# A change to a kernel

A Trainium2 kernel in Tile. Each change is traced through the code before it is run; then its result is given, and at the end why.

## The inputs

From the reference program:

~~~python
D_MODEL = 1024
BATCH = 1
SEQ = 2048
DEPTH = 1
A_HEADS = 8
A_HEAD_DIM = 64
A_WIDTH = A_HEADS * A_HEAD_DIM
DILATED_PATTERNS = ((128, 1), (512, 4), (2048, 16))
BLOCK = 128
B_HEADS = 8
B_NOPE_DIM = 64
B_ROPE_DIM = 32
B_V_DIM = 64
B_WIDTH = B_HEADS * B_V_DIM
Q_LORA_RANK = 256
KV_LORA_RANK = 128
ROPE_THETA = 10000.0
MIX_WIDTH = A_WIDTH + B_WIDTH
IN_SPLITS = (A_WIDTH, A_WIDTH, A_WIDTH, A_WIDTH, Q_LORA_RANK, KV_LORA_RANK, B_ROPE_DIM, B_WIDTH)
IN_WIDTH = A_WIDTH * 4 + Q_LORA_RANK + KV_LORA_RANK + B_ROPE_DIM + B_WIDTH
LN_EPS = 1e-5
RMS_EPS = 1e-6
DEEPNORM_ALPHA = (2 * DEPTH) ** 0.25
DEEPNORM_BETA = (8 * DEPTH) ** -0.25
kernel_name = "hybrid_dilated_mla_deepnorm"
_drawn_inputs = setup_inputs
def setup_inputs(seed: int = 0) -> dict:
    key = jax.random.key(seed)
    ks = jax.random.split(key, 9)
    f32 = jnp.float32
    x = jax.random.normal(ks[0], (BATCH, SEQ, D_MODEL), f32)
    w_in = jax.random.normal(ks[1], (D_MODEL, IN_WIDTH), f32) * D_MODEL ** -0.5
    q_norm_g = 1.0 + 0.02 * jax.random.normal(ks[2], (Q_LORA_RANK,), f32)
    w_uq = jax.random.normal(ks[3], (Q_LORA_RANK, B_HEADS * (B_NOPE_DIM + B_ROPE_DIM)), f32) * Q_LORA_RANK ** -0.5
    kv_norm_g = 1.0 + 0.02 * jax.random.normal(ks[4], (KV_LORA_RANK,), f32)
    w_ukv = jax.random.normal(ks[5], (KV_LORA_RANK, B_HEADS * (B_NOPE_DIM + B_V_DIM)), f32) * KV_LORA_RANK ** -0.5
    w_o = jax.random.normal(ks[6], (MIX_WIDTH, D_MODEL), f32) * (MIX_WIDTH ** -0.5) * DEEPNORM_BETA
    ln_g = 1.0 + 0.02 * jax.random.normal(ks[7], (D_MODEL,), f32)
    ln_b = 0.02 * jax.random.normal(ks[8], (D_MODEL,), f32)
    return {"x": x, "w_in": w_in, "q_norm_g": q_norm_g, "w_uq": w_uq, "kv_norm_g": kv_norm_g,
            "w_ukv": w_ukv, "w_o": w_o, "ln_g": ln_g, "ln_b": ln_b}
def setup_inputs(seed=0):
    import zlib
    import numpy as np
    out = dict(_drawn_inputs(seed))
    spreads = {}
    factors = {'q_norm_g': 8.0, 'w_uq': 2.702, 'kv_norm_g': 8.0, 'ln_g': 2.862, 'ln_b': 2.991}
    for name, (base, spread) in spreads.items():
        noise = np.random.default_rng([zlib.crc32(name.encode()), seed]).standard_normal(out[name].shape)
        drawn = base * np.exp(spread * noise) if base else spread * noise
        out[name] = __import__('jax').numpy.asarray(drawn.astype(out[name].dtype))
    for name, factor in factors.items():
        out[name] = (out[name] * factor).astype(out[name].dtype)
    return out
~~~

## The kernel

This version passes the check below. Parts that the changes do not touch are left out, as marked.

~~~python
from collections import deque
from contextlib import ExitStack
import numpy as np
import concourse.bass as bass
import concourse.tile as tile
from concourse import mybir
F32 = mybir.dt.float32
F32R = mybir.dt.float32r
BF16 = mybir.dt.bfloat16
AF = mybir.ActivationFunctionType
ALU = mybir.AluOpType
AX = mybir.AxisListType
PSUM = bass.MemoryType.PSUM
DRAM = bass.MemoryType.DRAM
P = 128
S = 2048
D = 1024
KT = D // P
NC = 4
CH = S // NC
NB = S // P
HEADS = 8
PAIRS = HEADS // 2
NEG = -1.0e30
LN_EPS = 1e-5
RMS_EPS = 1e-6
HOLD = 13
UQE = 20
SCB = 3
GFIRST = 4
GPAUSE = 5
LEAD = 42
TA = 0.22
TB = 0.28
TC = 0.22
TD = 0.25
K1T = (1.0, 6, 6.0)
WOT = (16, 18.5, 21, 26, 25, 28)
MARG = 2.5
MARGL = 0.0
MXT = 3
SPL = 8
D1 = 1.5
D2 = 1
D3 = 1.5
D4 = 1
LEVELS = 4
NL = 2**LEVELS - 1
EX = 3 + NL
UADD = 2
LAG = 1
XSB = 2
WARM = 12
GB = 2
GW = 9
RB = 2
HB = 2
# ... lines 58 to 64 stand in the diff
T2 = 0.4
G2 = 1
AI = 13
AD = lambda kb, h, i: kb % 3 == 1 or i >= AI
WSD = 0b0000
WSV = lambda g: WSD >> g & 1
MSV = lambda g: False
EPD = 1
EPL = 1
WP = 0
WL = 2
OB = 2
EB = 5
EX2 = 2
LSB = 1
LEAD4 = 98
ALPHA = 2.0 ** 0.25
SCALE_B = 96.0 ** -0.5
INV_FREQ = [
    "0x1.0000000000000p+0", "0x1.1feb340000000p-1", "0x1.43d1360000000p-2", "0x1.6c310e0000000p-3",
    "0x1.99999a0000000p-4", "0x1.ccab860000000p-5", "0x1.030dc40000000p-5", "0x1.235a720000000p-6",
    "0x1.47ae140000000p-7", "0x1.7089380000000p-8", "0x1.9e7c6e0000000p-9", "0x1.d22a500000000p-10",
    "0x1.0624de0000000p-10", "0x1.26d42c0000000p-11", "0x1.4b96be0000000p-12", "0x1.74eea60000000p-13",
]
MT = {"cq": (0, 1), "ckv": (2,), "ak": (3, 4, 5, 6), "aq": (7, 8, 9, 10), "ag": (11, 12, 13, 14), "bg": (15, 16, 17, 18)}
NMT = 19
def f32(ap):
    return ap.bitcast(F32)
def dma(eng, out, in_):
    out, in_ = (f32(t) if t.dtype == F32R else t for t in (out, in_))
    eng.dma_start(out=out, in_=in_)
def strip(ap):
    return ap.rearrange("p (r i) -> p i r", r=16)
def flat(ap):
    return ap
def nat(ap):
    return ap.rearrange("p (i r) -> p i r", r=16)
# ... lines 102 to 118 left out
class Order:
# ... lines 120 to 125 left out
    def _pin(self, ins):
        if self.prev is not None:
            self.tc.add_manual_dep(
                ins.ins, self.prev.name,
                mybir.DependencyInfo(mybir.DependencyClass.NoSync, mybir.DependencyReason.DATA), reason="order")
# ... lines 131 to 135 left out
    def plan(self, work, span):
        self.flush()
        self.side = deque(work)
        self.every = span / max(1, len(work))
        self.debt = 0.0
# ... lines 141 to 148 left out
class InOrder:
    def __init__(self, tc, engine):
        self.tc, self.engine, self.prev = tc, engine, None
    def __getattr__(self, name):
        def call(*args, **kwargs):
            ins = getattr(self.engine, name)(*args, **kwargs)
            if self.prev is not None:
                self.tc.add_manual_dep(
                    ins.ins, self.prev.name,
                    mybir.DependencyInfo(mybir.DependencyClass.NoSync, mybir.DependencyReason.DATA), reason="order")
            self.prev = ins.ins
            return ins
        return call
def body(ctx, tc, a, out):
    nc = tc.nc
    pe, act = Order(tc), InOrder(tc, nc.scalar)
# ... lines 165 to 174 left out
    av = scratch("av", [PAIRS, S, P])
# ... lines 176 to 180 left out
    mdr = scratch("mdr", [PAIRS, 3, 2, S])
    sums = scratch("sums", [2 * PAIRS * NC, 2, CH])
# ... lines 183 to 207 left out
    def load_pair(p, sync=nc.sync, room=None):
# ... lines 209 to 232 left out
        def order(h, x, i, copy):
# ... lines 234 to 238 left out
            copy(t.rearrange("p (b j) -> p b j", j=P)[:, b], k)
        n = ("x0", "k0", "q0", "x1", "k1", "q1", "vb", "vc", "va")
        return d, dict(zip(n, [lambda h=h, f=f: f(h) for h in range(2) for f in (xx, ky, qy)] + [vb, vc, va]), order=order)
    with ExitStack() as p1:
# ... lines 243 to 257 left out
        def load_w(j, pool=None, tags=("wh", "wl"), parts=1):
# ... lines 259 to 262 left out
            for i in range(parts):
# ... lines 264 to 266 left out
                nc.scalar.copy(h[:, ks], t[:, ks])
# ... lines 268 to 274 left out
        def spill(st, o, hi_d, lo_d, scale=1.0):
# ... lines 276 to 278 left out
            nc.vector.scalar_tensor_tensor(out=l, in0=o, scalar=scale, in1=f32(h), op0=ALU.mult, op1=ALU.subtract)
            dma(nc.sync, out=hi_d, in_=h)
            dma(nc.sync, out=lo_d, in_=l)
        def spill_rough(st, o, dst):
            b = st.tile([P, CH], BF16, tag="rough", name="rough", bufs=RB)
            act.copy(b, o)
            dma(nc.sync, out=dst, in_=b)
# ... lines 286 to 289 left out
        def spill_q(st, o, i, cols):
# ... lines 291 to 293 left out
            nc.scalar.copy(strip(h), nat(o))
            nc.vector.tensor_sub(strip(l), nat(o), strip(f32(h)))
# ... lines 296 to 307 left out
        with ExitStack() as p1a:
            sm = p1a.enter_context(tc.tile_pool(name="sm", bufs=1))
            st = p1a.enter_context(tc.tile_pool(name="sta", bufs=3))
            def load_x(c):
# ... lines 312 to 318 left out
                def split(k):
                    t = st[k - k % 2][:, k % 2, :]
                    act.copy(xh(c, k), t)
                    eng = nc.vector if c == 0 or k == 7 or (c == 1 and k % 2) else nc.gpsimd
                    eng.tensor_sub(xl(c, k), t, f32(xh(c, k)))
# ... lines 324 to 330 left out
            def split_w3(j, k):
                h, l = (t[:, k : k + 2] for t in w3[j])
                t = wraw[j // 2][:, j % 2, k : k + 2]
                act.copy(h, t)
# ... lines 335 to 337 left out
            loads, splits = load_x(0)
            o3 = [mm() for _ in range(3)]
            for k in range(0, KT, 2):
                load_w3(0, k)
                loads[k // 2]()
# ... lines 343 to 352 left out
            for c in range(NC):
                cols = slice(c * CH, (c + 1) * CH)
                if c == 0:
                    loads, splits = load_x(1)
                    for k in range(4):
                        loads[k]()
# ... lines 359 to 363 left out
                    pe.plan(splits[SPL:] + more[:2] + rest[:2] + more[2:3] + rest[2:4] + more[3:] + rest[4:], 3 * 24 - 2)
                if c == 2:
                    loads, splits = load_x(3)
                    pe.plan(loads[:2] + splits[:2] + loads[2:3] + splits[2:4] + loads[3:] + splits[4:], 3 * 24 - 2)
                for j in range(3):
# ... lines 369 to 376 left out
                    def square_sum(j=j, cols=cols, v=v, q=q):
                        for x in range(4):
                            pe.matmul(v[32 * x : 32 * x + 32], ones, q[:, x * P : (x + 1) * P], start=(j != 1), stop=(j != 0))
                        if j:
                            t = sm.tile([P, P], F32, tag="ssq", name="ssq")
                            act.copy(t, v)
# ... lines 383 to 392 left out
        def inverse_roots():
            v = krp.tile([P, 2, NB], F32, name="msq")
            dma(nc.sync, out=v, in_=ssq.rearrange("a (p n) -> p a n", n=NB))
            for i, width in enumerate((256, 128)):
                nc.vector.tensor_scalar(out=v[:, i], in0=v[:, i], scalar1=1.0 / width, scalar2=RMS_EPS,
                                        op0=ALU.mult, op1=ALU.add)
            r = krp.tile([P, 2, NB], F32, name="rrt")
            act.activation(r, v, AF.Sqrt)
            nc.vector.reciprocal(r, r)
            for f in (r, r):
                nc.vector.tensor_mul(v, v, f)
            nc.vector.tensor_scalar(out=v, in0=v, scalar1=-0.5, scalar2=1.5, op0=ALU.mult, op1=ALU.add)
# ... lines 405 to 407 left out
        with ExitStack() as p1v:
            vp = p1v.enter_context(tc.tile_pool(name="vp", bufs=1))
            st = p1v.enter_context(tc.tile_pool(name="stv", bufs=1))
            wvs = []
            for hf in range(2):
                cs = slice(0, 256) if hf == 0 else slice(256, 544)
                w = cs.stop - cs.start
                wv = [vp.tile([P, KT, w], F32R, name=f"{t}{hf}") for t in ("vh", "vl")]
                for k in range(0, KT, 2):
                    t = wp.tile([P, KT * P], F32, tag="ws", name="wu")
                    tv = t[:, 0 : 2 * w].rearrange("p (k n) -> p k n", k=2)
                    dma(nc.sync, out=tv, in_=a["wv"][:, k : k + 2, cs])
                    nc.scalar.copy(wv[0][:, k : k + 2, :], tv)
# ... lines 421 to 424 left out
            for hf in range(2):
# ... lines 426 to 428 left out
                for n in range(NB):
# ... lines 430 to 436 left out
                    if hf:
                        nc.scalar.copy(kr[:, n, :], o[:, 256:288])
                    dma(nc.sync, out=av[2 * hf : 2 * hf + 2, n * P : (n + 1) * P].rearrange("a s d -> s a d"),
                        in_=v[:, 0:256].rearrange("p (a d) -> p a d", a=2))
        def load_up(pool, name, cols):
            h = pool.tile([P, cols], F32R, name=name + "h")
            l = pool.tile([P, cols], F32R, name=name + "l")
            for s in range(0, cols, 512):
                t = wp.tile([P, KT * P], F32, tag="ws", name="wu")
                dma(nc.sync, out=t[:, 0:512], in_=a[name][:, s : s + 512])
                nc.scalar.copy(h[:, s : s + 512], t[:, 0:512])
# ... lines 448 to 456 left out
        with ExitStack() as p1k:
            up = p1k.enter_context(tc.tile_pool(name="upk", bufs=1))
            st = p1k.enter_context(tc.tile_pool(name="stk", bufs=3))
# ... lines 460 to 471 left out
            def ukv(c):
# ... lines 473 to 498 left out
                def rot():
# ... lines 500 to 504 left out
                    act.copy(h, o[0:32, :])
# ... lines 506 to 510 left out
            items = []
            work[0][0]()
            for c in range(NC):
                items += work[c][1][:2] + ([work[c + 1][0]] if c + 1 < NC else []) + work[c][1][2:]
            pe.plan(items, 8 * 24 - 6)
# ... lines 516 to 521 left out
        with ExitStack() as p1q:
            up = p1q.enter_context(tc.tile_pool(name="upq", bufs=1))
            st = p1q.enter_context(tc.tile_pool(name="stq", bufs=2))
# ... lines 525 to 559 left out
            for i in range(4):
# ... lines 561 to 565 left out
                if i == 1:
                    work = [uq(c) for c in range(NC)]
                    items = []
                    work[0][0]()
                    for c in range(NC):
                        items += work[c][1][:3] + ([work[c + 1][0]] if c + 1 < NC else []) + work[c][1][3:]
                    pe.plan(items, 3 * 4 * 24 - UQE)
# ... lines 573 to 575 left out
        with ExitStack() as p1g:
# ... lines 577 to 585 left out
            def guard(p):
                todo, tiles = [], []
                def load():
                    kh = gp.tile([P, S], BF16, tag="kh", name="kh", bufs=GB)
                    qh = qz[p % 2]
                    for cs in (slice(0, S // 2), slice(S // 2, S)):
                        dma(nc.sync, out=kh[:, cs], in_=dx[0, 0, p * P : (p + 1) * P, cs])
                        for h in range(2):
                            rows = slice(64 * h, 64 * h + 64)
                            dma(nc.sync, out=qh[rows, h, cs], in_=aqn[(2 * p + h) * 64 : (2 * p + h + 1) * 64, cs])
                        if p == 0:
                            es = slice(0, 6) if cs.start == 0 else slice(6, 12)
                            dma(nc.sync, out=bias[:, es], in_=a["bias"][:, es])
                    tiles.extend((kh, qh, gp.tile([P, 3, 32], F32, tag="m", name="m", bufs=2)))
                    fill(*tiles)
                def fill(kh, qh, m):
# ... lines 602 to 613 left out
                def block(g):
                    o = ps.tile([P, 512], F32, tag="nm", name="mx", bufs=2)
                    for i, (q, k, n, e, dst) in enumerate(todo[g : g + 2]):
                        pe.matmul(o[:, i * 256 : i * 256 + n], q, k, start=True, stop=True)
                    for i, (q, k, n, e, dst) in enumerate(todo[g : g + 2]):
                        oi = o[:, i * 256 : i * 256 + n]
                        nc.vector.tensor_tensor_reduce(
                            out=oi, in0=oi, in1=bias[:, e, 256 - n : 256], scale=1.0,
                            scalar=-3.0e38, op0=ALU.add, op1=ALU.max, accum_out=dst[:, 0:1])
                def last():
# ... lines 624 to 630 left out
                    dst = mdr[p, 0].rearrange("h (c r b i) -> b (h c) r i", c=4, r=16, b=4)
                    for b in range(4):
                        dma(nc.sync, out=dst[b], in_=t[b * 8 : b * 8 + 8, 0, :].rearrange("p (r i) -> p r i", i=8))
                    dst = mdr[p, 1].rearrange("h (c u v i) -> v (h c) u i", c=4, u=4, v=4)
                    for v in range(4):
                        dma(nc.sync, out=dst[v], in_=t[v * 8 : v * 8 + 8, 1, :].rearrange("p (u i) -> p u i", u=4))
                    dst = mdr[p, 2].rearrange("h (c r i) -> h r c i", c=4, r=16)
                    for h in range(2):
                        dma(nc.sync, out=dst[h], in_=t[h * 16 : h * 16 + 16, 2, :].rearrange("p (c i) -> p c i", c=4))
                    u = gp.tile([32, 3, P], F32, tag="mu", name="mu")
# ... lines 641 to 650 left out
            for i, (dst, n) in enumerate(((dke, EX), (dqe[:, 0 : EX - 1], EX - 1))):
                dst = dst.rearrange("h r s -> h (r s)").rearrange("h (p j) -> h p j", p=16)
                extras += [(i, dst, lo, min(CH, n * P - lo)) for lo in range(0, n * P, CH)]
            def extra(i, dst, lo, n):
                af = gp.tile([P, CH], F32, tag="v", name="af", bufs=3)
                dma(nc.sync, out=af[:, 0:n], in_=a["ali"][i, :, lo : lo + n])
                ar = gp.tile([P, CH], F32R, tag="v", name="ar", bufs=3)
                nc.scalar.copy(ar[:, 0:n], af[:, 0:n])
                dma(nc.sync, out=dst[:, :, lo : lo + n], in_=ar[:, 0:n])
            first, loads = load_pair(0)
            gates = MT["ag"] + MT["bg"]
            w = {0: gate_w}
            seq = [(i, c) for i in range(6) for c in range(NC)]
            seq += [(i, c) for c in range(NC) for i in (6, 7)]
            for n, (i, c) in enumerate(seq):
                if n % 4 == 0 and n < 28:
                    w[n // 4 + 1] = load_w(gates[n // 4 + 1])
                if n == 0:
                    work = [guard(p) for p in range(PAIRS)]
                    work[0][0]()
                    dma(nc.sync, out=perm, in_=a["perm"])
                if n == 12:
                    for dst, src, w_ in ((msk[:, 0:512], a["mst"][:, 0:512], 512), (msk[:, 512:640], a["mst"][:, 512:640], 128),
                                         (mxb[:, 384:512], a["mxm"], 128)):
                        t = gp.tile([P, CH], F32, tag="v", name="mst", bufs=3)
                        dma(nc.sync, out=t[:, 0:w_], in_=src)
                        nc.gpsimd.tensor_copy(dst, t[:, 0:w_])
                if n == GFIRST:
                    items = []
                    for p, (_, blocks, (last, write)) in enumerate(work):
                        items += blocks + ([work[p + 1][0]] if p + 1 < PAIRS else []) + [pause] * 3 + [last]
                        items += [pause] * GPAUSE
                        if p:
# ... lines 684 to 690 stand in the diff
                if n == 30:
                    gl = big([P, 2, CH], F32, "gl")
                g = gp.tile([P, CH], F32, tag="v", name="g", bufs=3) if n < 30 else gl[:, n - 30, :]
                (act if n == 31 else nc.scalar).activation(g, o, AF.Silu)
                dma(nc.sync, out=gat[i * P : (i + 1) * P, c * CH : (c + 1) * CH], in_=g)
                for k in {25: ("k0", "k1", "x0"), 27: ("q0", "x1", "q1"), 29: ("vb", "vc")}.get(n, ()):
                    loads[k]()
                if n >= 28:
                    x, h = ((1, 0), (1, 1), (2, 0), (2, 1))[n - 28]
                    for i in range(4):
                        loads["order"](h, x, i, nc.scalar.copy if i % 2 else nc.gpsimd.tensor_copy)
# ... lines 702 to 708 stand in the diff
        more = big([P, 2, 2, 512], F32, "more") if EX2 else None
        turn = [0]
        def exps(extra=False):
            turn[0] += 1
            i = turn[0] % (EB + EX2)
            return more[:, i] if extra and i < EX2 else ep.tile([P, 2, 512], F32, tag="e", name="e", bufs=EB)
        def spsum():
            return ps.tile([P, 512], F32, tag="s", name="s", bufs=4)
        def xpsum(name):
            return ps.tile([P, 512], F32, tag="x", name=name, bufs=4 - OB)
        due = []
        def later(units, f):
            due.append([units, f])
        def go_on(w):
            for d in due:
                d[0] -= w
            for d in [d for d in due if d[0] <= 0]:
                due.remove(d)
                d[1]()
        held = []
        def chain(stream, g, three=False):
            stream = list(stream)
            for n in range(0, len(stream), g):
                two = stream[n : n + g]
                for s_, r_, w in two:
                    s_(w)
                    go_on(w)
                left = sum(w for _, _, w in two) * (1 - (TA + TB + TC if three else 2 * T2))
                k = max(0, len(held) - (0 if three else LAG))
                for i in range(k):
                    held.pop(0)()
                    pe.tick(left * (1 - TD if i else TD) if k == 2 and three else left / k)
                if not k:
# ... lines 742 to 753 left out
        def pv(o, vt, items, es, first, last):
            for i, (of, blk, lo, hi) in enumerate(items):
                for h in range(2):
                    pe.matmul(of(o[64 * h : 64 * h + 64, :]), vt[:, blk, 64 * h : 64 * h + 64], es[h][:, lo:hi],
                              start=(first and i == 0), stop=(last and i == len(items) - 1))
        def divide(acc, cols, y, view, i, then):
# ... lines 760 to 764 left out
            act.copy(t, l[:, 0:256])
            u = ep.tile([P, 8], F32, tag="u", name="u", bufs=2)
            dma(act, out=u, in_=t.rearrange("(x p) n -> x p n", x=4)[:, 0])
            r = ep.tile([P, 512], F32, tag="r", name="r", bufs=2)
            def invert():
                dve.reciprocal(u, u)
                dma(sp, out=sums[i].rearrange("h (p j) -> (h p) j", j=8), in_=u)
                later(D2, spread)
            def spread():
                for h in range(2):
                    dma(sp, out=r[64 * h : 64 * h + 64], in_=sums[i, h].partition_broadcast(64))
                later(D3, finish)
            def finish():
                dve.tensor_mul(view(y), view(y), r if view is flat else strip(r))
                later(D4, then)
            later(D1, invert)
        def attend(p, d):
            acc, osum = [], []
            late = lambda which: p < PAIRS - 1 or which > 0
            def scores(h, e, which, blocks, first):
                n = sum(w for _, _, w in blocks)
                s = spsum()
                if not late(which):
                    pe.matmul(s[:, 0:n], identb, msk[:, 0:n], start=True, stop=False)
                x = 0 if which == 2 and h and first else which
                for y, kq in enumerate("XY"):
                    kt_, qt = (d["X", h][:, 0], d["X", h][:, 1]) if kq == "X" else (d["KY", h, x if y else 0], d["QY", h])
                    off = 0
                    for i, (kf, qf, w) in enumerate(blocks):
                        pe.matmul(s[:, off : off + w], kf[y if x else 0](kt_), qf(qt), start=bool(late(which) and kq == "X" and i == 0),
                                  stop=(kq == "Y" and i == len(blocks) - 1))
                        off += w
                act.activation(e[:, h, 0:n], s[:, 0:n], AF.Exp, scale=0.125)
            def strike(e, which, n):
                pat = (((1, 16), (16, 8)), ((1, 4), (4, 32)), ((1, 128),))[which]
                for first, sign in ((0, 1), (1, -1)) if which < 2 else ((0, 1),):
# ... lines 801 to 807 stand in the diff
            def unit(specs, finish, more=None):
                es, box, first = [], [], not stream
                def s_(i, w):
                    which, blocks = specs[i][:2]
                    e = exps(True)
                    for h in range(2):
                        scores(h, e, which, blocks, first)
                        pe.tick(w * T2)
                    if late(which):
                        strike(e, which, sum(w_ for _, _, w_ in blocks))
                    es.append([e[:, h] for h in range(2)])
                def r_(i):
                    if i == 0:
                        box.append(ps.tile([P, 512], F32, tag="o", name="o", bufs=OB))
                    pv(box[0], d[specs[i][3]], specs[i][2], es[i], i == 0, i == len(specs) - 1)
                    if more and i == 0:
                        pv(box[0], d[specs[0][3]], [more], over[0], False, False)
                    if i == len(specs) - 1:
                        finish(box[0], es)
                for i in range(len(specs)):
                    stream.append((lambda w, i=i: s_(i, w), lambda i=i: r_(i), 1.0))
            for v in range(4):
                t1 = (1, [(K2(0, v), Q2(0, v, 2), 256), (K2(2, v), Q2(2, v, 2), 256)],
                      [(cut(0, 256), v, 0, 256), (cut(256, 512), 8 + v, 256, 512)], "vb")
                t2 = (1, [(K2(1, v), Q2(1, v, 2), 256), (K2(3, v), Q2(3, v, 1), 128)],
                      [(cut(128, 384), 4 + v, 0, 256), (cut(384, 512), 12 + v, 256, 384)], "vb")
                t3 = (2, [(K3(4 * u + v), Q3(4 * u + v), 128) for u in range(4)],
                      [((lambda o_, u=u: o_.rearrange("p (c u i) -> p u c i", c=4, u=4)[:, u]), 4 * u + v,
                        u * 128, (u + 1) * 128) for u in range(4)], "vc")
                def finish(o, es, v=v):
                    if v == 0:
                        acc.extend(ep.tile([P, S], F32, tag="acc", name="acc", bufs=2) for _ in range(2))
                        osum.extend(ep.tile([P, 512], F32, tag="osum", name="osum", bufs=5) for _ in range(4))
                    for h in range(2):
# ... lines 842 to 854 stand in the diff
                n = 4 * c
                t1 = (0, [(K1(n), Q1(n, 2), 256), (K1(n + 2), Q1(n + 2, 2), 256)],
                      [(cut(0, 256), n, 0, 256), (cut(256, 512), n + 2, 256, 512)], "va")
                w = 256 if c < 3 else 128
                t2 = (0, [(K1(n + 1), Q1(n + 1, 2), 256), (K1(n + 3), Q1(n + 3, w // P), w)],
                      [(cut(128, 384), n + 1, 0, 256), (cut(384, 512), n + 3, 256, 384)], "va")
                def finish(o, es, c=c):
# ... lines 862 to 868 stand in the diff
                            x2 = over[0][h].rearrange("p (b r i) -> p b r i", b=4, r=16)
# ... lines 870 to 883 stand in the diff
        def load_k2(p, h):
            t = big([P, S], F32R, "k2")
            ks[p, 2, h] = t
            for x in range(2):
                dma(sp, out=t[32 * x : 32 * x + 32, :], in_=krh)
            dma(sp, out=t[64:128, :], in_=bkh[(2 * p + h) * 64 : (2 * p + h + 1) * 64])
        def load_k1(p, h):
            t = big([P, S], F32R, "k1")
            ks[p, 1, h] = t
            for x, src in enumerate((bkl, bkh)):
                dma(sp, out=t[64 * x : 64 * x + 64, :], in_=src[(2 * p + h) * 64 : (2 * p + h + 1) * 64])
        def load_v(p):
            t = big([P, NB, P], F32, "vl")
            ks[p, "v"] = t
            dma(sp, out=t, in_=bv.rearrange("(n p) d -> p n d", p=P)[:, :, p * P : (p + 1) * P])
        def load_k3():
            t = big([P, S], F32R, "k3")
            ks[3] = t
            for h in range(2):
                dma(sp, out=t[64 * h : 64 * h + 32, :], in_=krl)
                dma(sp, out=t[64 * h + 32 : 64 * h + 33, :], in_=dke[0, 1:2, :])
        quarters = []
        def quarter():
            if not quarters:
                quarters.extend((ep.tile([P, 4, CH], F32R, tag="va", name="q3", bufs=2), 0))
            quarters[1] += 1
            return quarters[0][:, quarters[1] % 4, :]
        def load_q(p, Q):
            cols = slice(Q * CH, (Q + 1) * CH)
            t = big([P, 4, CH], F32R, "ql")
            q3 = quarter()
            for hs, r, src, n in ((slice(2, 4), 0, brh, 32), (slice(2, 4), 32, brl, 32), (slice(2, 4), 64, bqh, 64),
                                  (slice(0, 2), 0, bqh, 64), (slice(0, 2), 64, bql, 64)):
# ... lines 917 to 920 left out
        steps = [(p, Q) for p in range(PAIRS) for Q in reversed(range(NC))]
        ks, qs = {}, {}
        def guard3(i):
# ... lines 924 to 928 left out
            def one(h, j, kc):
# ... lines 930 to 934 left out
                dst = m[:, h * 4 + j, kc : kc + 1]
                if kc < Q:
                    dve.tensor_reduce(out=dst, in_=o, op=ALU.max, axis=AX.X)
                else:
                    dve.tensor_tensor_reduce(
                        out=o[:, 0:n], in0=o[:, 0:n], in1=mxb[:, 512 - n : 512], scale=1.0, scalar=-3.0e38,
                        op0=ALU.add, op1=ALU.max, accum_out=dst)
# ... lines 942 to 955 left out
        def attend3(i):
# ... lines 957 to 960 left out
            acc = [ep.tile([P, CH], F32, tag="osum", name="ac", bufs=5) for h in range(2)]
# ... lines 962 to 964 left out
            def span(kb):
                j = max(0, kb - 4 * Q)
                return j * 128, 512 - j * 128
            def s_(kb, w):
                lo, n = span(kb)
                kc = slice(kb * P, (kb + 1) * P)
                ss = [spsum() for h in range(2)]
                for h in range(2):
                    s = ss[h]
                    pe.matmul(s[:, 0:n], k1[h][:, kc], q1[h][:, lo:512], start=True, stop=False)
                    pe.matmul(s[:, 0:n], k2[h][:, kc], q2[h][:, lo:512], start=False, stop=False)
                    if h == 0:
                        pe.tick(w * TA)
                    if h:
                        pe.tick(w * TB)
                for h in range(2):
                    b = 64 * h
                    pe.matmul(ss[h][:, 0:n], k3[b : b + 33, kc], q3[b : b + 33, lo:512], start=False, stop=True)
                pe.tick(w * TC)
                pair = exps()
                for h in range(2):
                    e = pair[:, h]
                    if kb >= 4 * Q:
                        dve.tensor_add(ss[h][:, 0:128], ss[h][:, 0:128], msk[:, 512:640])
                    act.activation(e[:, 0:n], ss[h][:, 0:n], AF.Exp, scale=SCALE_B)
                    tiles[kb].append(e)
            def r_(kb):
                lo, n = span(kb)
                if kb == 0:
                    box.append(ps.tile([P, 512], F32, tag="o", name="o3", bufs=OB))
                o = box[0]
                es = tiles[kb]
                for h in range(2):
# ... lines 998 to 1004 stand in the diff
                        eng.tensor_add(acc[h][:, lo:512], tiles[0][h][:, lo:512], es[h][:, 0:n])
                    elif kb:
                        eng.tensor_add(acc[h][:, lo:512], acc[h][:, lo:512], es[h][:, 0:n])
                if kb == last:
                    later(EPD, epilogue)
            def epilogue():
                cols = slice(Q * CH, (Q + 1) * CH)
                rows = slice(512 + p * P, 512 + (p + 1) * P)
                g = ep.tile([P, 512], F32, tag="g", name="g3", bufs=3)
                dma(sp, out=g, in_=gat[rows, cols])
                dve.tensor_mul(g, box[0], g)
                later(EPL, lambda: divide(acc, slice(0, CH), g, flat, (PAIRS + p) * NC + Q,
                                          lambda: dma(sp, out=mixd[rows, cols], in_=g)))
            return [(lambda w, kb=kb: s_(kb, w), lambda kb=kb: r_(kb), span(kb)[1] / 512) for kb in range(last + 1)]
        weight = [4 * Q + 2.5 for _, Q in steps]
        total = sum(weight)
        work, lasts = deque(), []
        for i, (p, Q) in enumerate(steps):
            load, units, last = guard3(i)
            head = [load if i else (lambda: None)]
            if not i:
                load0 = load
            if Q == NC - 1 and p:
                head = [lambda p=p: load_k2(p, 0), lambda p=p: load_k2(p, 1), load]
            for n, f in enumerate(head):
                work.insert(max(0, len(work) - 9 + 2 * n), f)
            work.extend(units[:3])
            if i:
                work.append(hold)
            work.extend(units[3:])
            hold = last
            lasts.append(last)
        work.append(hold)
        count = len(work)
        points = [(0, LEAD)] + [(sum(weight[:i]) - MARG, work.index(l) + 1) for i, l in enumerate(lasts)]
        points[-1] = (points[-1][0] - MARGL, points[-1][1])
        points[1] = (0, max(LEAD, points[1][1]))
        points = points[1:]
        hull = [points[0]]
        while hull[-1] != points[-1]:
            x, y = hull[-1]
            hull.append(max((q for q in points if q[0] > x), key=lambda q: ((q[1] - y) / (q[0] - x), q[0])))
        points = hull
        done = 0
        def ahead(units):
            nonlocal done
            n = max(0, int(np.interp(units, *zip(*points))) - done)
            done += n
            return [work.popleft() for _ in range(n)]
        def room():
            return ep.tile([P, NB, P], F32, tag="va", name="va", bufs=2)
        cur, loads = load_pair(0, sp, room)
        cur.update(first)
        later(2, loads["va"])
        for p in range(PAIRS):
            stream = attend(p, cur)
            if p + 1 < PAIRS:
                cur, loads = load_pair(p + 1, sp, room)
                for k, t in LT.items():
# ... lines 1064 to 1070 stand in the diff
                                      lambda: load_k1(0, 0), lambda: load_k1(0, 1), lambda: load_v(0), load0)):
                    later(t, f)
                chain(stream[:HOLD], G2)
                pe.plan(ahead(0), len(stream) - HOLD)
                chain(stream[HOLD:], G2)
        wo = [[], []]
        order = [6, 7, 4, 5, 2, 3, 0, 1]
        def load_wo(g):
            for hl in range(2):
                wo[hl].append(big([P, 2, D], F32R, "wo"))
            t = ep.tile([P, 2, D], F32, tag="acc", name="wos", bufs=2)
            dma(sp, out=t, in_=a["wo"][:, 2 * g : 2 * g + 2, :])
# ... lines 1083 to 1089 stand in the diff
            t = ep.tile([P, KT, 256], F32, tag="va", name="mf", bufs=2) if g == order[0] else big([P, KT, 256], F32, "mf")
            dma(sp, out=t, in_=mixd.rearrange("(k p) s -> p k s", p=P)[:, :, g * 256 : (g + 1) * 256])
            h = big([P, KT, 256], F32R, "mh")
# ... lines 1093 to 1099 stand in the diff
        def load_rows(n):
            t = (big([P, 2, D], F32, "xz") if n % 2 else ep.tile([P, 2, D], F32, tag="acc", name="xz", bufs=2))
            dma(sp, out=t[:, 0, :], in_=a["x"][n * P : (n + 1) * P, :])
            return t
        units = 0
        for i, (p, Q) in enumerate(steps):
            units += weight[i]
            pe.plan(ahead(units), weight[i] - (SPL2 if i == len(steps) - 2 else SPI))
            if Q == NC - 2 and p + 1 < PAIRS:
                for t, f in zip(K1T, (lambda p=p: load_k1(p + 1, 0), lambda p=p: load_k1(p + 1, 1), lambda p=p: load_v(p + 1))):
                    later(t, f)
            if i == len(steps) - 4:
                mix = []
                for t, f in zip(WOT, [lambda g=g: load_wo(g) for g in range(4)] + [
                        lambda: mix.append(load_mix(order[0])), lambda: mix.append(load_rows(2 * order[0]))]):
                    later(t, f)
            chain(attend3(i), 2, True)
        finish()
        ln = ep.tile([P, 2, D], F32, tag="va", name="ln", bufs=2)
        lng, lnb = ln[:, 0, :], ln[:, 1, :]
        for t, n in ((lng, "lng"), (lnb, "lnb")):
# ... lines 1121 to 1150 stand in the diff
            for b in range(2):
                n = 2 * g + b
                t = xz
                if b == 0 or i < 7:
                    xz = load_rows(n + 1 if b == 0 else 2 * order[i + 1])
                if b == 0 and i < 7:
                    cur = load_mix(order[i + 1])
                blk = slice(b * P, (b + 1) * P)
                end = i == 7 and b == 1
                stt = ep.tile([P, 4, 6], F32, tag="st", name="st4", bufs=2)
                parts = [(x, x + 256) for x in range(0, D, 256)] if end else [(0, CH), (CH, D)]
                for x, (lo, hi) in enumerate(parts):
                    fs = slice(lo, hi)
# ... lines 1164 to 1172 stand in the diff
    f = np.float32
    inv = np.array([float.fromhex(v) for v in INV_FREQ], dtype=f)
    ang = (np.arange(S, dtype=f)[:, None] * inv[None, :]).astype(np.float64)
    cos, sin = np.cos(ang).astype(f), np.sin(ang).astype(f)
    cos = np.concatenate([cos, cos], 1)
    sin = np.concatenate([-sin, sin], 1)
    order = np.arange(S).reshape(4, 32, 16).transpose(0, 2, 1).reshape(-1)
    c = {}
    c["cosq"], c["sinq"] = np.tile(cos.T, (4, 1)), np.tile(sin.T, (4, 1))
    for n, v in (("cosk", cos), ("sink", sin)):
        c[n] = v.reshape(NB, P, 32).transpose(1, 0, 2)
    j = np.arange(P)
    j1 = j.reshape(8, 16).T.reshape(-1)
    j2 = j.reshape(32, 4).T.reshape(-1)
    cur, prev = (np.where(m, 0.0, NEG) for m in (j[:, None] <= j1[None, :], j[:, None] >= j1[None, :]))
    c["mst"] = np.concatenate([cur, prev, cur, prev, np.where(j[:, None] <= j[None, :], 0.0, NEG)], 1)
    c["mxm"] = np.where(j[:, None] >= j[None, :], 0.0, NEG)
    rel = j[:, None] + 128 - np.arange(256)[None, :]
    c["bias"] = np.stack([np.where((rel >= 0) & (rel <= 128), -8.0 * 2.0 ** -e * rel, NEG) for e in range(-3, 9)], 1)
    c["perm"] = np.stack([j[:, None] == q[None, :] for q in (j1, j2)], 1)
    t, ks, qs = np.arange(S), [], []
    for b in range(LEVELS):
        bit, head = t >> (10 - b) & 1, t >> (11 - b)
        for v in range(2**b):
            ks.append(NEG * ((head == v) & (bit == 1)))
            qs.append(((head == v) & (bit == 0))[order])
    one, k, q = np.ones(S), [], []
    for h in range(HEADS):
        slope = 8.0 * 2.0 ** -(h + 1)
        k += [slope * np.arange(S), one] + ks + [one]
        q += [one, -slope * order] + qs
    k, q = (np.stack(r, 0).reshape(P, -1) for r in (k, q))
    c["ali"] = np.stack([k, np.pad(q, ((0, 0), (0, P)))], 0)
    c["ident"] = np.eye(P, dtype=f)
    return {k: np.ascontiguousarray(v.astype(f)) for k, v in c.items()}
def layout(x, w_in, q_norm_g, w_uq, kv_norm_g, w_ukv, w_o, ln_g, ln_b):
# ... lines 1209 to 1224 left out
    return {k: np.ascontiguousarray(v) for k, v in d.items()}
def kernel(**inputs):
# ... lines 1227 to 1230 left out
    aps = {k: nc.dram_tensor(k, v.shape, mybir.dt.from_np(v.dtype), kind="ExternalInput").ap() for k, v in arrays.items()}
# ... lines 1232 to 1236 left out
~~~

## The check

Each version is built for the chip and then run in the instruction-level simulator with its race detector on. The run must end, and the outputs must be finite and agree with the reference within bounds. A version can fail by a data race, a semaphore race, a deadlock, NaN or inf, wrong values, a read of memory that it has not written, or a refusal by the build. The simulator fills memory that was never written with NaN and refuses most reads of bytes that still belong to an earlier tile. Tile gives a tile its slot at its first write; tiles of one tag take their slots in the order in which the code first writes them, while other ready work may be reordered; a deadlock over slots is found when the kernel is built. The race detector takes semaphore waits and drains, with what follows from them, as order. Queue order serves between TensorE's matmuls and transposes, except in the row-tile case below; on another engine it does not order a compute instruction's write after an earlier compute instruction's read, whatever the distance. It also counts as data races, when nothing orders them, two engines on one PSUM bank and 32-partition quadrant, reads included; two matmuls from different row tiles of one tiling mode into one bank and quadrant; and two Pool instructions in which different Q7 cores both read or both write the same 16 partitions, the cores being counted from each operand's start partition. A wait on an engine's compute instruction covers its earlier compute instructions. Most reads of SBUF or PSUM bytes last written under another tensor's name are refused, padding included.

## Change 1, to the kernel above

~~~diff
--- before.py
+++ after.py
@@ -58,7 +58,7 @@
 SPL2 = 1
 SPI = 0
 XT = 8
-W1 = 1
+W1 = 2
 LT = {"k0": 1, "k1": 2, "x0": 11.3, "q0": 11.6, "x1": 12.3, "q1": 12.6, "vb": 15, "vc": 20.1, "va": 27}
 LTO = {(1, 0): (5, 6, 7, 8), (1, 1): (8.3, 9, 10, 11), (2, 0): (13, 14, 15, 16), (2, 1): (20.2, 21, 22, 23)}
 KT3 = (1.0, 4.0, 14.0, 16.0, 18.0, 17.0, 7.0)
@@ -684,7 +684,7 @@
                             items.insert(len(items) - len(blocks) - GPAUSE - 4 + GW, hold)
                         hold = write
                     items.append(hold)
-                    pe.plan(items, (30 - GFIRST) * 24 - 1)
+                    pe.plan(items, (28.5 - GFIRST) * 24)
                 if XT <= n < XT + len(extras):
                     extra(*extras[n - XT])
                 o = m_tile(w[i], c)
@@ -702,7 +702,7 @@
             pe.flush()
             act.activation(perm[:, 0, 0:1], perm[:, 0, 0:1], AF.Exp)
     sp = InOrder(tc, nc.sync)
-    dve = nc.vector
+    dve, pool = InOrder(tc, nc.vector), InOrder(tc, nc.gpsimd)
     with ExitStack() as p24:
         ep = p24.enter_context(tc.tile_pool(name="ep", bufs=1))
         ps = p24.enter_context(tc.tile_pool(name="ps2", bufs=1, space=PSUM))
@@ -801,7 +801,7 @@
                     v = e.rearrange("p h (b j) -> p (h b) j", j=128)
                     if which < 2:
                         v = v[:, first :: 4 if first and n < 512 else 2].rearrange("p b (r i) -> p b r i", r=pat[0][1])
-                    nc.gpsimd.affine_select(out=v, in_=v, compare_op=ALU.is_ge, fill=0.0, base=0,
+                    pool.affine_select(out=v, in_=v, compare_op=ALU.is_ge, fill=0.0, base=0,
                                             pattern=[[0, v.shape[1]]] + [[sign * x, y] for x, y in pat],
                                             channel_multiplier=-sign)
             stream = []
@@ -842,13 +842,13 @@
                         dst = acc[h].rearrange("p (c u v i) -> p v c u i", c=4, u=4, v=4)[:, v]
                         x1, x2 = (e[h].rearrange("p (c u i) -> p c u i", c=4, u=4) for e in es[0:2])
                         x3 = es[2][h].rearrange("p (u c i) -> p c u i", c=4, u=4)
-                        eng = nc.vector if h < UADD else nc.gpsimd
+                        eng = dve if h < UADD else pool
                         eng.tensor_add(dst, x1, x3)
                         eng.tensor_add(dst[:, 1:4], dst[:, 1:4], x2[:, 0:3])
                     ov = o.rearrange("p (c u i) -> p c u i", c=4, u=4)
                     for c in range(4):
                         dst = osum[c].rearrange("p (u v i) -> p v u i", u=4, v=4)[:, v]
-                        nc.vector.tensor_copy(dst, ov[:, c])
+                        dve.tensor_copy(dst, ov[:, c])
                 unit([t1, t2, t3], finish)
             over = []
             for c in range(4):
@@ -862,7 +862,7 @@
                     for h in range(2):
                         dst = acc[h][:, c * CH : (c + 1) * CH].rearrange("p (r b i) -> p b r i", r=16, b=4)
                         x1, x2 = (e[h].rearrange("p (b r i) -> p b r i", b=4, r=16) for e in es)
-                        eng = nc.gpsimd if h < WP or (h < WL and p == PAIRS - 1) else nc.vector
+                        eng = pool if h < WP or (h < WL and p == PAIRS - 1) else dve
                         eng.tensor_add(dst, dst, x1)
                         eng.tensor_add(dst[:, 1:4], dst[:, 1:4], x2[:, 0:3])
                         if c:
@@ -870,14 +870,14 @@
                             eng.tensor_add(dst[:, 0], dst[:, 0], x2[:, 3])
                     over[:] = es[1:]
                     dst = osum[c].rearrange("p (r b i) -> p b r i", r=16, b=4)
-                    nc.vector.tensor_add(dst, dst, o.rearrange("p (b r i) -> p b r i", b=4, r=16))
+                    dve.tensor_add(dst, dst, o.rearrange("p (b r i) -> p b r i", b=4, r=16))
                     later(W1, lambda: epilogue(c))
                 unit([t1, t2], finish, (cut(0, 128), n - 1, 384, 512) if c else None)
             def epilogue(c):
                 cols = slice(c * CH, (c + 1) * CH)
                 g = ep.tile([P, 512], F32, tag="g", name="g", bufs=3)
                 dma(sp, out=g, in_=gat[p * P : (p + 1) * P, cols])
-                nc.vector.tensor_mul(nat(g), strip(osum[c]), nat(g))
+                dve.tensor_mul(nat(g), strip(osum[c]), nat(g))
                 divide(acc, cols, g, nat, p * NC + c,
                        lambda: dma(sp, out=mixd[p * P : (p + 1) * P, cols], in_=g))
             return stream
@@ -998,7 +998,7 @@
                     pe.matmul(o[64 * h : 64 * h + 64, lo:512], v[:, kb, 64 * h : 64 * h + 64], es[h][:, 0:n],
                               start=(kb == 0), stop=(kb == last))
                 for h in range(2):
-                    eng = dve if AD(kb, h, i) else nc.gpsimd
+                    eng = dve if AD(kb, h, i) else pool
                     if kb == 1:
                         if lo:
                             eng.tensor_copy(acc[h][:, 0:lo], tiles[0][h][:, 0:lo])
@@ -1064,7 +1064,7 @@
                     later(t, loads[k])
                 for (x, h), ts in LTO.items():
                     for i, t in enumerate(ts):
-                        later(t, lambda h=h, x=x, i=i, f=loads["order"]: f(h, x, i, act.copy if x == 2 or i % 2 else nc.gpsimd.tensor_copy))
+                        later(t, lambda h=h, x=x, i=i, f=loads["order"]: f(h, x, i, act.copy if x == 2 or i % 2 else pool.tensor_copy))
                 chain(stream, G2)
             else:
                 for t, f in zip(KT3, (lambda: load_k2(0, 0), lambda: load_k2(0, 1), load_k3,
@@ -1083,7 +1083,7 @@
             def split(k, cs):
                 h, l = (wo[hl][g][:, k, cs] for hl in range(2))
                 act.copy(h, t[:, k, cs])
-                (nc.vector if WSV(g) else nc.gpsimd).tensor_sub(l, t[:, k, cs], f32(h))
+                (dve if WSV(g) else pool).tensor_sub(l, t[:, k, cs], f32(h))
             for x in range(4):
                 later(2.5 + x / 2, lambda x=x: split(x // 2, slice(x % 2 * 512, x % 2 * 512 + 512)))
         def load_mix(g):
@@ -1093,7 +1093,7 @@
             l = ep.tile([P, KT, 256], F32R, tag="acc", name="ml", bufs=2) if g == order[0] else big([P, KT, 256], F32R, "ml")
             def split(k):
                 act.copy(h[:, k : k + 2], t[:, k : k + 2])
-                (nc.vector if MSV(g) else nc.gpsimd).tensor_sub(l[:, k : k + 2], t[:, k : k + 2], f32(h[:, k : k + 2]))
+                (dve if MSV(g) else pool).tensor_sub(l[:, k : k + 2], t[:, k : k + 2], f32(h[:, k : k + 2]))
             for k in range(0, KT, 2):
                 later(MXT + k / 4, lambda k=k: split(k))
             return h, l
@@ -1121,30 +1121,30 @@
             dma(sp, out=t, in_=a[n].partition_broadcast(P))
         cur, xz = mix
         eps = ep.tile([P, 1], F32, name="eps")
-        nc.vector.memset(eps, LN_EPS)
+        dve.memset(eps, LN_EPS)
         def norm(n, t, stt, cut):
             z = t[:, 1, :]
             mv = ep.tile([P, 2], F32, tag="mv", name="mv", bufs=2)
-            nc.vector.bn_aggr(out=mv, in_=stt)
+            dve.bn_aggr(out=mv, in_=stt)
             rs = ep.tile([P, 3], F32, tag="rs4", name="rs4", bufs=2)
             mu, var, r, h, neg = mv[:, 0:1], mv[:, 1:2], rs[:, 0:1], rs[:, 1:2], rs[:, 2:3]
             act.activation(r, var, AF.Sqrt, bias=eps)
-            nc.vector.tensor_scalar_mul(neg, mu, -1.0)
-            nc.vector.tensor_scalar_add(var, var, LN_EPS)
-            nc.vector.reciprocal(r, r)
-            nc.vector.scalar_tensor_tensor(out=h, in0=var, scalar=r, in1=r, op0=ALU.mult, op1=ALU.mult)
-            nc.vector.tensor_scalar(out=h, in0=h, scalar1=-0.5, scalar2=1.5, op0=ALU.mult, op1=ALU.add)
-            nc.vector.tensor_mul(r, r, h)
+            dve.tensor_scalar_mul(neg, mu, -1.0)
+            dve.tensor_scalar_add(var, var, LN_EPS)
+            dve.reciprocal(r, r)
+            dve.scalar_tensor_tensor(out=h, in0=var, scalar=r, in1=r, op0=ALU.mult, op1=ALU.mult)
+            dve.tensor_scalar(out=h, in0=h, scalar1=-0.5, scalar2=1.5, op0=ALU.mult, op1=ALU.add)
+            dve.tensor_mul(r, r, h)
             for fs, left in ((slice(0, cut), True), (slice(cut, D), False)):
                 g, b = lng[:, fs], lnb[:, fs]
                 if left:
-                    nc.vector.scalar_tensor_tensor(out=z[:, fs], in0=z[:, fs], scalar=mu, in1=g, op0=ALU.subtract, op1=ALU.mult)
-                    nc.vector.scalar_tensor_tensor(out=z[:, fs], in0=z[:, fs], scalar=r, in1=b, op0=ALU.mult, op1=ALU.add)
+                    dve.scalar_tensor_tensor(out=z[:, fs], in0=z[:, fs], scalar=mu, in1=g, op0=ALU.subtract, op1=ALU.mult)
+                    dve.scalar_tensor_tensor(out=z[:, fs], in0=z[:, fs], scalar=r, in1=b, op0=ALU.mult, op1=ALU.add)
                 else:
                     act.activation(z[:, fs], z[:, fs], AF.Identity, bias=neg)
-                    nc.gpsimd.tensor_mul(z[:, fs], z[:, fs], g)
+                    pool.tensor_mul(z[:, fs], z[:, fs], g)
                     act.mul(z[:, fs], z[:, fs], r)
-                    nc.gpsimd.tensor_add(z[:, fs], z[:, fs], b)
+                    pool.tensor_add(z[:, fs], z[:, fs], b)
                 dma(sp, out=out[n * P : (n + 1) * P, fs], in_=z[:, fs])
         for i, g in enumerate(order):
             mh, ml = cur
@@ -1164,9 +1164,9 @@
                     y = spsum()[:, 0 : hi - lo]
                     drain(three(y, lambda k: mh[:, k, blk], lambda k: ml[:, k, blk],
                                 lambda k: wo[0][k // 2][:, k % 2, fs], lambda k: wo[1][k // 2][:, k % 2, fs], KT))
-                    nc.vector.scalar_tensor_tensor(out=t[:, 1, fs], in0=t[:, 0, fs], scalar=ALPHA, in1=y,
+                    dve.scalar_tensor_tensor(out=t[:, 1, fs], in0=t[:, 0, fs], scalar=ALPHA, in1=y,
                                                    op0=ALU.mult, op1=ALU.add)
-                    nc.vector.bn_stats(out=stt[:, x, :], in_=t[:, 1, fs])
+                    dve.bn_stats(out=stt[:, x, :], in_=t[:, 1, fs])
                     go_on(4 / len(parts))
                 norm(n, t, stt[:, 0 : len(parts), :], 768 if end else CH)
 def constants():
~~~

### Trace

1. The diff in order, what each hunk touches.
 - `W1` 1 to 2: the delay, in stream units, before `epilogue(c)` in `attend`. It moves when tag "g" (bufs=3), `osum[c]` and `acc` are used.
 - `pe.plan` span: (30-4)*24-1 = 623 becomes (28.5-4)*24 = 588. Guard work is emitted at a denser rate.
 - `dve` and `pool` become `InOrder` wrappers, so each call through them is pinned behind the previous one.
 - `strike`, the adds into `acc`, the copies into `osum`, the epilogue multiply, the attend3 adds, the order copies, the `wo`/`mf` splits and the final norm go through the wrappers. Shapes, indices and engines are unchanged.

2. Span change. `items` is emitted from a queue at a pace, `self.every = span / max(1, len(work))`. The order inside the queue stays, and `pe.flush()` empties it after the loop. PE calls go through `pe`. Tiles "mx" (2 banks) are written and reduced inside one `block`, so a denser pace leaves writer and reader adjacent. No cycle shows in the printed lines. The `Order` internals are left out.

3. Names. Does every `pool` use see the new object? `pool` is bound next to `sp`, before `strike`, `finish`, `split` and `norm` are defined. `load_w` and `load_up` have their own `pool` parameter and are earlier. `InOrder.__getattr__` forwards `affine_select`, `tensor_add`, `tensor_copy` and `tensor_sub`, and returns `ins`. Operands of Pool calls remain SBUF tiles; PSUM operands remain on `dve`. Legality is unaltered.

4. Lag of `chain` in `attend`, with g = 1 and `LAG` = 1. In one iteration: `s_(w)`, then `go_on(1.0)`, then `k = len(held) - 1` pops. The append to `held` lies in left-out lines, but the held list is the only carrier of `r_`. With an append at the end of each iteration, iteration n finds r(n-2) and r(n-1) and pops r(n-2). The lag is 2 iterations. The relative spacing used below does not depend on that figure.

5. Times of `finish` in the second half of `attend`. The stream has 4*3 = 12 specs for v and then 4*2 = 8 for c. The c units end at specs 13, 15, 17, 19, so `finish(c)` runs at iterations 15, 17, 19, 21 (21 is iteration 1 of the next pair). Each calls `later(W1, ...)` after that iteration's `go_on`.

6. Acc and osum against the next pair. With `W1 = 2`, `epilogue(3)` runs in `go_on` of iteration 23. The next pair's v = 0 `finish` is spec 2, popped at 24. It first writes the new `acc` (bufs=2) and `osum` (bufs=5). The old readers are emitted at 23: the multiply of `osum[3]`, and the part of `divide` that takes `acc` before `act.copy(t, l...)`, partly left out. Emission precedes the new writes by one iteration, so these two tags close.

7. Tag "g" against its own store. Is slot 0 released before the fourth tile? `divide` calls `later(D1, invert)` with D1 = 1.5. An entry made in `go_on` is first decremented in the next `go_on`, because the decrement loop runs before the callbacks. For an epilogue at iteration E: `invert` at E+2 (1.5, 0.5, -0.5), `spread` at E+3 (D2 = 1), `finish` at E+5 (D3 = 1.5), `then` at E+6 (D4 = 1). `then` is `dma(sp, out=mixd[...], in_=g)`, the last reader of g.

8. Old values, `W1 = 1`. The epilogues run at 16, 18, 20, 22. `then(0)` is due at 22, its entry appended in `go_on` of iteration 21. The entry for `epilogue(3)` is appended by `finish(3)` in the same iteration 21, but after `go_on`. In `due`, `then(0)` stands first. At iteration 22 the store of g0 is emitted, then the load of g3. That order is consistent with three slots.

9. New values, `W1 = 2`. The epilogues run at 17, 19, 21, 23. `then(0)` is due at 17+6 = 23, its entry appended in `go_on` of iteration 22. The entry for `epilogue(3)` was appended at iteration 21 with value 2: 1 at 22, 0 at 23. So in `due`, `epilogue(3)` stands before `then(0)`. The loop `for d in [d for d in due if d[0] <= 0]` keeps list order, so at iteration 23 `epilogue(3)` is called first.

10. Effect. `epilogue(3)` makes the fourth "g" tile of pair 0 and emits `dma(sp, out=g, in_=gat[...])`, its first write. Slots: g0, g1, g2 (iterations 17, 19, 21) hold all three. g1's store comes at 25 and g2's at 27, so g3 needs g0. The store of g0 is emitted after this load, on the same `sp = InOrder(tc, nc.sync)`. `add_manual_dep` pins every later `sp` call behind the previous one. Therefore the load of g3 waits for g0's slot, whose release needs the store of g0, and that store is pinned behind the load of g3. The cycle is closed.

11. Can anything break it? Reordering of ready work cannot, since the pin is an explicit edge. Another "g" slot cannot: `bufs=3`, and "g3" in attend3 is a later use of the same tag. A different lag would shift `finish(0)` and `finish(3)` alike, six iterations apart, so the tie stays. Pairs 0 to 2 call `chain(stream, G2)` with w = 1.0, so the count is the same.

12. Remaining wrappers. Pins on `dve` and `pool` follow code order. The norm chain, the splits and the attend3 adds are emitted producer before consumer; `eng` for kb = 1 copies and adds stay in order on one engine. Cross-engine order still comes from Tile's tracking, and pins only add edges. No race arises from them.

13. Forecast. The fault met first is the slot cycle on tag "g" in pair 0, certain on every schedule because the store of g0 is pinned behind the load that needs its slot. The build should find a deadlock before any value is computed. The wrappers and the plan span are not expected to fail earlier.

Verdict before the run: it deadlocks (chance of passing: 4 in 100).

### Result

The version deadlocked.

~~~text
DeadlockException: Deadlock detected!
Tile g_6619 (needed by I-6620, InstDMACopy from kernel.py::154) is waiting for a slot of tag 'g' (without tag= or offset=, a tile's tag is its name) of pool 'ep' (bufs=3); all of that tag's slots are held by g_6409, g_6472, g_6544.
Tile o_6792 (needed by I-6793, InstMatmult from kernel.py::133) is waiting for a slot of tag 'o' (without tag= or offset=, a tile's tag is its name) of pool 'ps2' (bufs=2); all of that tag's slots are held by o_6597, o_6705.
If the tiles on a line above must be live at the same time, raise bufs= for their tag or give some of them another tag.
  line 1233, in kernel: with tile.TileContext(nc) as tc, ExitStack() as ctx:
~~~

## Trying a fix

Steps 9 and 10 found it: g_6619 is the fourth load, g_6409 the slot behind its later store; o_6792 follows through pinned `dve`. A repair can emit that store earlier; `D3` needs no space. Likewise `ml` in tag "acc" precedes the last `wos` subtractions on pinned `pool`; `MXT` delays it.

~~~diff
--- before.py
+++ after.py
@@ -39,9 +39,9 @@
 MARG = 2.5
 MARGL = 0.0
-MXT = 3
+MXT = 5.5
 SPL = 8
 D1 = 1.5
 D2 = 1
-D3 = 1.5
+D3 = 1
 D4 = 1
 LEVELS = 4
~~~

With `D3 = 1` the store of the first g falls at iteration 22, before the fourth load at 23, and `W1 = 2` stays. With `MXT = 5.5` the first `ml` write falls at 30.75 units, after the last `wos` subtraction at 30; in the final loop the last splits fall at 8 of 8 units. No tile grows. The remaining risk is a slot cycle through left-out guard lines under the new pins. Chance of passing: 77 in 100.

The patched version deadlocked.

~~~text
DeadlockException: Deadlock detected!
Tile o_8106 (needed by I-8107, InstMatmult from kernel.py::133) is waiting for a slot of tag 'o' (without tag= or offset=, a tile's tag is its name) of pool 'ps2' (bufs=2); all of that tag's slots are held by o_7937, o_8031.
Tile q3_7960 (needed by I-7966, InstDMACopy from kernel.py::154) is waiting for a slot of tag 'va' of pool 'ep' (bufs=2); all of that tag's slots are held by va_7573, va_7957.
If the tiles on a line above must be live at the same time, raise bufs= for their tag or give some of them another tag.
  line 1233, in kernel: with tile.TileContext(nc) as tc, ExitStack() as ctx:
~~~

### A second try, on top of the first

The wait on tag "g" is gone; another cycle that it hid now shows. q3_7960 and va_7957 come in one `go_on`, the seventh of the last pair (`LT` 27, `KT3` 7.0). The gap back to va_7573 makes it likely that pair's "vb", loaded through `room` and read up to v = 3. With `W1 = 2` pair 2's `epilogue(3)` runs one iteration later, so its `spread` falls into that same `go_on`, behind `load0`. On pinned `sp` it waits for q3's slot; `finish`'s multiply waits for r; on pinned `dve` the v = 1 copies that free o_7937 wait behind it. PE stops at o_8106, before vb's last read. A repair can put `load0` after `spread`; one unit does so and keeps `W1`, the pins and all sizes.

~~~diff
--- before.py
+++ after.py
@@ -62,5 +62,5 @@
 LT = {"k0": 1, "k1": 2, "x0": 11.3, "q0": 11.6, "x1": 12.3, "q1": 12.6, "vb": 15, "vc": 20.1, "va": 27}
 LTO = {(1, 0): (5, 6, 7, 8), (1, 1): (8.3, 9, 10, 11), (2, 0): (13, 14, 15, 16), (2, 1): (20.2, 21, 22, 23)}
-KT3 = (1.0, 4.0, 14.0, 16.0, 18.0, 17.0, 7.0)
+KT3 = (1.0, 4.0, 14.0, 16.0, 18.0, 17.0, 8.0)
 T2 = 0.4
 G2 = 1
~~~

At 8.0 `load0` is emitted one iteration after `spread`, so the multiply on `dve` no longer depends on q3, the v = 1 copies free their o tile, and PE reaches the last read of vb. Only the store of g waits behind q3. The load still precedes the guard work planned after `HOLD`. The risk is a like wait at the later k1, k3 and v loads, whose slots rest on left-out lines. Chance of passing: 66 in 100.

The patched version passed the check.

The run confirms the patched version as a whole; it was not run on a chip. The patch cures both cycles by emission order and keeps `W1 = 2` and every pin. `D3` and `KT3` are each borne out by the message that went away; `MXT = 5.5` was not tested alone. It gives up lead time for `load0` and the mix splits. That vb comes through `room` was a guess at left-out lines. The second try's "another cycle that it hid" is false by the printed delays and the lag of step 4: with `D3 = 1.5` the multiply in `finish` falls into the ninth `go_on` of the last pair, after the v = 1 copies, which follow the eighth, so o_7937 would have been freed. `D3 = 1` moved the multiply into the eighth, ahead of those copies. "Only the store of g waits behind q3" is too narrow: `load_q`'s later transfers on `sp` likely wait too.

## Why change 1 failed

The first cycle is as step 10 gives it. The rule: on an engine pinned to code order, the last reader of a slot has to be emitted before the write that reuses the slot. Before the change the list order at a tie alone kept that for "g".

The second run showed a second cycle, which crosses engines and which `W1 = 2` and the pins on `dve` closed only together with the first try's `D3 = 1`. A pinned queue that waits for a slot holds back all that is emitted after it, so nothing behind it may be needed to free that slot. Here `spread` stood behind `load0` on `sp`, the multiply in `finish` waited for `spread`, and on `dve` the copies out of "o" stood behind the multiply. PE could then not reach the read that frees the "va" slot.

Two things protected these lines before: with `W1 = 1` `spread` came one `go_on` before `load0`, and an unpinned `nc.vector` could let ready copies go ahead of the multiply.

On a chip. The build stops while the instructions are being ordered, so no program exists and nothing reaches a chip.

The trace in hindsight. The forecast of a deadlock was right. Steps 7 to 10 decided the first fault and hold: six iterations from epilogue to store, the tie at 23, the order of `due`, the `sp` pin. Step 4 rested on an unprinted append to `held`, step 6 on part of `divide`, step 2 on the internals of `Order`. The first message does not print the pair, so "pair 0" in step 13 stays likely.

The trace did not foresee the wait on tag 'o'. The cycle on "va" was not yet closed in change 1, where `D3` was still 1.5. What step 12 missed is the wait of `ml` in tag "acc" for the last `wos` subtractions, which stand behind its first write on `pool`; it follows from the printed delays, and no message shows it. Step 12 looked at the new pins for races and not for slot waits; "pins only add edges" is true, but an added edge can close a cycle. Step 6 followed `epilogue(3)` past the pair's end for "acc" and "osum", and not for the `sp` queue, where the next pair's loads meet its `spread`; that meeting closed a cycle only once `D3` was 1. The patched version passed with the pins kept.

To carry over. When a delay in a deferred-call list changes and the DMA queue is pinned to code order, count in iterations whether the last reader of the oldest slot is emitted before the load that reuses it. At a tie, work out which entry was appended first. Where other engines are pinned too, follow the wait through each queue: nothing behind a blocked load may be needed to free its slot. A repair that moves a deferred call needs the same count on every pinned queue.
